# A change to a kernel

A Trainium2 kernel in raw Bass. Each change is traced through the code before it is run; then its result is given, and at the end why.

## The inputs

From the reference program:

~~~python
D_MODEL = 1024
BATCH = 1
SEQ = 256
DEPTH = 1
ATT_HEADS = 8
ATT_KV_HEADS = 2
ATT_HEAD_DIM = 64
ATT_GROUP = ATT_HEADS // ATT_KV_HEADS
WINDOW = 128
ATT_BLOCK = 128
RET_HEADS = 4
RET_KEY_DIM = 128
RET_VAL_DIM = 256
RET_CHUNK = 128
D_FF = -(-8 * D_MODEL // (3 * 256)) * 256
EPS = 1e-6
ATT_Q_W = ATT_HEADS * ATT_HEAD_DIM
ATT_KV_W = ATT_KV_HEADS * ATT_HEAD_DIM
RET_QK_W = RET_HEADS * RET_KEY_DIM
RET_V_W = RET_HEADS * RET_VAL_DIM
IN_WIDTHS = (ATT_Q_W, ATT_KV_W, ATT_KV_W, RET_QK_W, RET_QK_W, RET_V_W, RET_V_W, D_MODEL, D_MODEL)
D_IN = sum(IN_WIDTHS)
CHUNK = 64
MIX_A_WIDTH = D_MODEL // 2
MIX_B_WIDTH = D_MODEL - MIX_A_WIDTH
A_GROUPS = 8
A_GROUP_DIM = MIX_A_WIDTH // A_GROUPS
A_BLOCK = 128
B_HEADS = 8
B_HEAD_DIM = MIX_B_WIDTH // B_HEADS
B_LEFT_CHUNKS = 8
B_BAND = (B_LEFT_CHUNKS + 1) * CHUNK
REL_CLIP = 128
PEER_HEADS = 8
PEER_NKEYS = 128
PEER_EXPERTS = PEER_NKEYS * PEER_NKEYS
PEER_QDIM = 256
PEER_HALF = PEER_QDIM // 2
PEER_TOPK = 16
def setup_inputs(seed=0):
    out = dict(first_inputs(seed))
    for name, value in second_inputs(seed + 1).items():
        if name != "x":
            out[name + "_2"] = value
    return out
def setup_inputs(seed=0):
    import zlib
    import numpy as np
    out = dict(_drawn_inputs(seed))
    spreads = {}
    factors = {'norm_mix': 3.041,
     'att_sinks': 9.862,
     'ret_gn_gain': 6.869,
     'norm_ffn': 3.694,
     'ln_mix_g_2': 3.991,
     'gmlp_norm_g_2': 20.04,
     'q_norm_g_2': 8.0,
     'k_norm_g_2': 8.0,
     'rel_bias_2': 22.477,
     'ln_ffn_g_2': 64.0,
     'gmlp_b_s_2': 3.485}
    for name, (base, spread) in spreads.items():
        noise = np.random.default_rng([zlib.crc32(name.encode()), seed]).standard_normal(out[name].shape)
        drawn = base * np.exp(spread * noise) if base else spread * noise
        out[name] = __import__('jax').numpy.asarray(drawn.astype(out[name].dtype))
    for name, factor in factors.items():
        out[name] = (out[name] * factor).astype(out[name].dtype)
    return out
~~~

## The kernel

This version passes the check below. Parts that the changes do not touch are left out, as marked.

~~~python
import math
from contextlib import ExitStack
# ... lines 3 to 9 stand in the diff
    f32, f32r, u32 = mybir.dt.float32, mybir.dt.float32r, mybir.dt.uint32
    ALU, ACT, AX = mybir.AluOpType, mybir.ActivationFunctionType, mybir.AxisListType
    ds = bass.ds
    P = 128
    S, D = x.shape[1], x.shape[2]
    TB = S // P
    KD = D // P
    EPS = 1e-6
    MASKED = -1e30
# ... lines 19 to 21 left out
    FF = w_gate.shape[2]
    IN2 = w_in_2.shape[2]
    HALF = D // 2
# ... lines 25 to 27 left out
    CHUNK = 512
    AQ, AK, AV, RQ, RKO, RVO = 0, 512, 640, 768, 1280, 1792
    RG, GA, GR = 2816, 3840, 4864
    IN1 = w_in.shape[2]
# ... lines 32 to 39 left out
        at, first = 0, {}
# ... lines 41 to 51 left out
                     ("norm4_00", 1), ("norm4_10", 1), ("mixed_11", 1), ("norm4_01", 1), ("norm4_11", 1))
    MM = numbered(("s_att", 6), ("ret_s", 4), ("o_att", 2), ("ret_state", 2), ("ret_o", 4),
                  ("s_band", 6), ("o_band_0", 1), ("gate", 2), ("o_band_1", 1), ("first_s", 1), ("second_s", 1), ("s_0_1", 1),
                  ("s_1", 2), ("s_2", 2), ("s_3", 2))
    RS = numbered(("norm1", 1), ("ret", 1), ("norm2", 2), ("final", 2), ("band", 1), ("gate", 1), ("norm4", 2))
    NORM = numbered(("norm2", 1), ("norm3", 1), ("norm4", 1))
    HEAD_Q = CHUNK // 2
    M_SECOND = C_OUT2 + 1
    FILLED_FIRST, FILLED_SECOND = C_OUT2 + 3, C_OUT2 + 4
# ... lines 61 to 72 stand in the diff
            return ctx.enter_context(nc.sbuf_tensor(name, shape, dt))
        def sem(name):
            return ctx.enter_context(nc.semaphore(name))
        RAW, BIG, ARENA = 4 * 2048, TB * IN1 + 512, 12288
        AT_RAW = 0
# ... lines 78 to 90 stand in the diff
        uv_at = [AT_BIG + 2 * D * i for i in range(4)] + [AT_ARENA + 8192, AT_SPARE, AT_BIG + 10240, AT_ARENA + 2048]
        uv_ring = [at(f"uv_ring{i}", uv_at[i], [P, 2 * D]) for i in range(RING)]
        proj = at("proj", AT_BIG, [P, TB, IN1])
        proj2 = at("proj2", AT_BIG, [P, TB, IN2])
        ffn_row = at("ffn_row", AT_BIG + 2048, [P, D])
        mix2_row = at("mix2_row", AT_BIG + 3072, [P, D])
        rel_toep = at("rel_toep", AT_BIG + TB * IN2, [P, HEADS, 256])
        final_row = at("final_row", AT_BIG + 7168, [P, D])
        peer_row = at("peer_row", AT_BIG + 10240, [P, D])
# ... lines 100 to 103 left out
        qT = at("qT", AT_ARENA + 6144, [HD, HEADS, S])
        kT = at("kT", AT_ARENA + 8192, [HD, KV_HEADS, S])
        ret_qk = at("ret_qk", AT_ARENA + 8704, [P, RH, 2, S])
        attT = [at("attT_hi", AT_ARENA + 10752, [P, 4, S], f32r), at("attT_lo", AT_ARENA, [P, 4, S], f32r)]
        ret_s = xn[:, 0, :].rearrange("p (h c i) -> p h c i", h=RH, c=TB)
        state = xn[:, 1, :].rearrange("p (h v) -> p h v", h=RH)
        ffT = [at("ffT_hi", AT_ARENA, [P, 22, S], f32r), at("ffT_lo", AT_ARENA + 22 * S, [P, 22, S], f32r)]
        ff_rows = xn[:, 0, :].rearrange("p (a b n) -> p a b n", a=2, b=TB)
        ff_silu = xn[:, 1, :].rearrange("p (a b n) -> p a b n", a=2, b=TB)
        kT2 = at("kT2", AT_ARENA + 8192, [HD, HEADS, S])
        sq = at("sq", AT_ARENA + 10240, [P, D])
        qp = at("qp", AT_ARENA, [P, TB, CHUNK])
        qpT = at("qpT", AT_ARENA + 1024, [P, 4, S])
        out2_split = [[at(f"out2_{name}{q}", place, [P, 1024], f32r) for q, place in enumerate(places)] for name, places in (
            ("hi", (AT_BIG + 5120, AT_BIG + 6144, AT_BIG + 7168, AT_SPARE)),
            ("lo", (AT_ARENA + 8192, AT_ARENA + 9216, AT_SPARE + 1024, AT_ARENA)))]
        first_split = [[at(f"first_{name}{q}", place, [P, 2, HEAD_Q], f32r) for q, place in enumerate(places)] for name, places in (
            ("hi", [AT_ARENA + 6144 + 512 * q for q in range(4)]),
            ("lo", (AT_ARENA + 3072, AT_ARENA + 3584, AT_BIG + 11264, AT_BIG + 11776)))]
# ... lines 123 to 129 stand in the diff
        age = sb("age", [P, P])
        q_pos = sb("q_pos", [P, P])
        k_age = sb("k_age", [P, 1])
        decay_t = at("decay_t", AT_SPARE, [P, RH, P])
        decay_q = at("decay_q", AT_SPARE + 512, [P, RH, P])
        decay_k = sb("decay_k", [P, RH])
        sinks = sb("sinks", [P, HEADS])
        iota16 = sb("iota16", [P, TOPK])
        ws_t = at("ws_t", AT_SPARE + 1024, [P, 8, P])
# ... lines 139 to 151 left out
        T = AT_BIG + 8192
        tk_work = at("tk_work", T, [P, 2 * P])
        tk_rest = at("tk_rest", T + 256, [P, 2 * P])
        cand = at("cand", T + 512, [P, TOPK * TOPK])
        cand_rest = at("cand_rest", T + 768, [P, TOPK * TOPK])
        hit = at("hit", T + 1024, [P, TOPK, TOPK])
        expert = at("expert", T + 1280, [P, TB * PEER_HEADS, TOPK], u32)
        diag = [at(f"diag{i}", T + 1536 + 128 * i, [P, P]) for i in range(4)]
# ... lines 160 to 168 left out
        neg_best = [sb(f"neg_best{i}", [P, 1]) for i in range(2)]
        g_exp = [sb(f"g_exp{i}", [P, TOPK]) for i in range(2)]
        g_sum = [sb(f"g_sum{i}", [P, 1]) for i in range(2)]
        g_inv = sb("g_inv", [P, 1])
        g_soft = [sb(f"g_soft{i}", [P, TOPK]) for i in range(2)]
        hid = [sb(f"hid{i}", [P, TOPK]) for i in range(2)]
        hid_g = [sb(f"hid_g{i}", [P, TOPK]) for i in range(2)]
        wgt = [sb(f"wgt{i}", [P, TOPK]) for i in range(2)]
        gemm = [ctx.enter_context(nc.psum_tensor(f"gemm{i}", [P, CHUNK], f32)) for i in range(4)]
# ... lines 178 to 186 stand in the diff
        out2_hi_ready, out2_lo_ready = sem("out2_hi_ready"), sem("out2_lo_ready")
        first_hi_ready, first_lo_ready = sem("first_hi_ready"), sem("first_lo_ready")
        w_used = sem("w_used")
        g_filled = [sem("g_filled0"), sem("g_filled1")]
        g_free = [sem(f"g_free{i}") for i in range(4)]
        tr_hi = sem("tr_hi")
        tr_filled = sem("tr_filled")
        tr_out = [sem("tr_out0"), sem("tr_out1")]
        mm_filled = sem("mm_filled")
        mm_out = [sem("mm_out0"), sem("mm_out1")]
        consts_made, decay_made, decay_masked = sem("consts_made"), sem("decay_made"), sem("decay_masked")
        var_ready, sd_ready = sem("var_ready"), sem("sd_ready")
        normed = sem("normed")
        squared = sem("squared")
        final_ready = sem("final_ready")
        max_ready, exp_done, probs_ready = sem("max_ready"), sem("exp_done"), sem("probs_ready")
        sink_ready = sem("sink_ready")
        ret_kd_ready, ret_qd_ready, ret_ready = sem("ret_kd_ready"), sem("ret_qd_ready"), sem("ret_ready")
        merged_ready, ff_silu_ready = sem("merged_ready"), sem("ff_silu_ready")
        gate_v_ready, gated_ready, qk_normed = sem("gate_v_ready"), sem("gated_ready"), sem("qk_normed")
        rel_filled, rel_stored, rel_loaded = sem("rel_filled"), sem("rel_stored"), sem("rel_loaded")
        expert_ready, best_ready, gexp_done = sem("expert_ready"), sem("best_ready"), sem("gexp_done")
        row_free, row_dotted = sem("row_free"), sem("row_dotted")
        row_landed = [sem(f"row_landed{i}") for i in range(RING)]
        keys_landed = sem("keys_landed")
        v_landed = [sem("v_landed0"), sem("v_landed1")]
        half_added = sem("half_added")
        soft_ready, gelu_done, wgt_done, diag_ready = sem("soft_ready"), sem("gelu_done"), sem("wgt_done"), sem("diag_ready")
        out_ready, stored = sem("out_ready"), sem("stored")
        dve_held = sem("dve_held")
        dve_step, pool_step = sem("dve_step"), sem("pool_step")
# ... lines 218 to 237 left out
        def query_raw(n, q, cols):
            return raw[:, (C_QUERY + n) % 2, q // 2, (q % 2) * 1024:(q % 2 + 1) * 1024].rearrange("p (k n) -> p k n", k=2)[:, :, cols]
# ... lines 240 to 242 left out
            return w_split[i][:, q, :].rearrange("p (k n) -> p k n", k=2)
        FIRST_COLS = slice(0, HEAD_Q)
        QUERY_COLS = [slice(HEAD_Q, CHUNK)] + 3 * [slice(0, CHUNK)]
        def job_of(name, n):
            return (n % 2, n // 2) if name in NORM else (n // 2, n % 2)
        SQUARES = numbered(("norm1", 4), ("norm2", 4), ("final", 8), ("gate", 2), ("norm4", 4))
        ALL_SQUARES = SQUARES["norm4"] + 4
        IN2_COLS = [D, D + CHUNK, HALF, 2 * D, 0]
        @block.sync
# ... lines 252 to 267 stand in the diff
            def load(c, par, w, at, k_tiles=KD, width=CHUNK, halves=range(2)):
                kh = k_tiles // 2
                for half in halves:
                    half_free(c, half)
                    sp.dma_start(raw[:, par, half, 0:kh * width].rearrange("p (k n) -> p k n", k=kh),
                                 w.rearrange("(k p) n -> p k n", p=P)[:, half * kh:(half + 1) * kh, ds(at, width)]).then_inc(w_landed[par][half], 16)
            def load_ff(c, par, at):
                for half in range(2):
                    half_free(c, half)
                    dst = raw[:, par, half, :].rearrange("p (k n) -> p k n", k=KD // 2)
                    for off, w in ((0, w_gate[0]), (256, w_up[0])):
                        sp.dma_start(dst[:, :, off:off + 256], w.rearrange("(k p) n -> p k n", p=P)[:, half * 4:half * 4 + 4, ds(at, 256)]
                                     ).then_inc(w_landed[par][half], 16)
            def load_down(c, par, kk):
                for half in range(2):
                    half_free(c, half)
# ... lines 284 to 292 stand in the diff
            for n in range(2):
                load(C_ATT + n, n, w_att_o[0], n * CHUNK, k_tiles=4)
            for n in range(2):
                load(C_RET + n, n, w_ret_o[0], n * CHUNK)
            for n in range(2):
                load(C_OUT + n, n, w_out[0], n * CHUNK)
            with sp.Fori(0, 5) as i:
                for j in range(2):
                    load_ff(i * 2 + (C_FF + j), j, i * 512 + 256 * j)
            load_ff(C_FF + 10, 0, 10 * 256)
            load_down(C_DOWN, 1, 0)
            with sp.Fori(0, 5) as i:
                for j in range(2):
                    load_down(i * 2 + (C_DOWN + 1 + j), j, i * 4 + (2 + 2 * j))
            for n in range(5):
                load(C_IN2 + n, n % 2, w_in_2[0], IN2_COLS[n])
            for n in range(2):
                load(C_OUT2 + n, (C_OUT2 + n) % 2, w_out_2[0], n * CHUNK)
            load(C_QUERY, 1, peer_w_query_2[0], 0)
            def load_query(n, half):
                sp.dma_start(raw[:, (C_QUERY + n) % 2, half, :].rearrange("p (k n) -> p k n", k=KD // 2),
                             peer_w_query_2[0].rearrange("(k p) n -> p k n", p=P)[:, half * 4:half * 4 + 4, n * CHUNK:(n + 1) * CHUNK]
                             ).then_inc(w_landed[(C_QUERY + n) % 2][half], 16)
            for half in range(2):
                sp.wait_ge(out2_lo_ready, 2 * half + 2)
                load_query(1, half)
            for half in range(2):
                sp.wait_ge(first_lo_ready, 2 * half + 2)
                sp.wait_ge(lo_ready, 4 * M_SECOND + 2 * half + 2)
                load_query(2, half)
            for half in range(2):
                sp.wait_ge(lo_ready, 4 * (M_SECOND + 1) + 2 * half + 2)
                load_query(3, half)
            sp.wait_ge(out_ready, 1)
            sp.dma_start(out[0, 0:P, :], xn[:, 0, :]).then_inc(stored, 16)
            for n in range(2):
                sp.wait_ge(out_ready, n + 2)
                sp.dma_start(out[0, P:2 * P, n * CHUNK:(n + 1) * CHUNK], xn[:, 1, n * CHUNK:(n + 1) * CHUNK]).then_inc(stored, 16)
            sp.wait_ge(stored, 16 * 3)
        @block.gpsimd
        def _(pool):
            me = Steps(pool, pool_step)
            me.link(nc.gpsimd.memset(ident[:], 0.0))
            nc.gpsimd.affine_select(out=ident[:], in_=ident[:], compare_op=ALU.not_equal, fill=1.0, base=0,
                                    pattern=[[-1, P]], channel_multiplier=1).then_inc(ident_made, 1)
            nc.gpsimd.iota(age[:], pattern=[[1, P]], base=0, channel_multiplier=-1, allow_small_or_imprecise_dtypes=True).then_inc(consts_made, 1)
            nc.gpsimd.iota(q_pos[:], pattern=[[1, P]], base=1, channel_multiplier=0, allow_small_or_imprecise_dtypes=True).then_inc(consts_made, 1)
            nc.gpsimd.iota(k_age[:], pattern=[[0, 1]], base=P - 1, channel_multiplier=-1, allow_small_or_imprecise_dtypes=True).then_inc(consts_made, 1)
            nc.gpsimd.iota(iota16[:], pattern=[[1, TOPK]], base=0, channel_multiplier=0, allow_small_or_imprecise_dtypes=True).then_inc(consts_made, 1)
            me.put(nc.gpsimd.iota(neg_dist[:], pattern=[[1, 2 * P]], base=-P, channel_multiplier=-1, allow_small_or_imprecise_dtypes=True))
            me.settle()
            me.link(nc.gpsimd.affine_select(out=neg_dist[:], in_=neg_dist[:], compare_op=ALU.is_ge, fill=MASKED, base=P,
# ... lines 345 to 350 stand in the diff
            nc.gpsimd.affine_select(out=decay_t[:], in_=decay_t[:], compare_op=ALU.is_ge, fill=0.0, base=0,
                                    pattern=[[0, RH], [1, P]], channel_multiplier=-1).then_inc(decay_masked, 1)
            pool.wait_ge(rel_filled, 1)
            pool.dma_start(rel_dram[:], rel_ext[:]).then_inc(rel_stored, 16)
            pool.wait_ge(rel_stored, 16)
            pool.wait_ge(tr_filled, TR["merged"] + 4)
            pool.dma_start(ws_t[:], gmlp_ws_t).then_inc(aux_landed, 16)
            pool.dma_start(ffn_row[:], norm_ffn[0].partition_broadcast(P)).then_inc(ffn_landed, 16)
            pool.dma_start(rel_toep[:], bass.AP(tensor=rel_dram, offset=P, ap=[[1, P], [512, HEADS], [1, 256]])).then_inc(late_landed, 16)
# ... lines 360 to 371 left out
            for n in range(TB * PEER_HEADS):
                pool.wait_ge(expert_ready, n + 1)
                for k in range(TOPK):
# ... lines 375 to 382 left out
                    nc.gpsimd.indirect_dma_start(
                        out=uv_ring[k % RING][:, 0:(2 * D if whole else D)], out_offset=None, in_=peer_uv,
                        in_offset=bass.IndirectOffsetOnAxis(ap=expert[:, n, k:k + 1], axis=0),
                    ).then_inc(row_landed[k % RING], 16)
            for k in range(APART, TOPK):
                nc.gpsimd.indirect_dma_start(
                    out=uv_ring[k % RING][:, D:2 * D], out_offset=None, in_=peer_uv,
                    element_offset=D, in_offset=bass.IndirectOffsetOnAxis(ap=expert[:, LAST, k:k + 1], axis=0),
                ).then_inc(v_landed[k - APART], 16)
        @block.scalar
        def _(act):
            nc.scalar.preload_act_table(ACT.Sqrt)
            def hi(prev, par, landed_at, n=1024, quarters=range(4)):
                for q in quarters:
                    if q % 2 == (prev is None and q < 2):
                        act.wait_ge(w_landed[par][q // 2], landed_at)
# ... lines 399 to 403 left out
                    if prev is None and q == 0:
                        act.wait_ge(w_first, 16)
                    nc.scalar.activation(w_split[0][:, q, 0:n], raw[:, par, q // 2, (q % 2) * n:(q % 2 + 1) * n], ACT.Copy).then_inc(hi_ready, 1)
            def hi_at(c, **kw):
                hi(c - 1, c % 2, landed(c), **kw)
            def squares(b, half, spill=None):
                cols = slice(half * CHUNK, (half + 1) * CHUNK)
                nc.scalar.activation(junk[:, 4 + 2 * b + half if spill is None else spill, :], x_sb[:, b, cols], ACT.Square, scale=D ** -0.5,
# ... lines 412 to 421 left out
            def root(name, width):
                act.wait_ge(var_ready, RS[name] + 1)
                nc.scalar.activation(sd[:, 0:width], var[:, 0:width], ACT.Sqrt).then_inc(sd_ready, 1)
            def tile_out(c, par, b, dst, func=ACT.Copy, scale=1.0, width=CHUNK):
                act.wait_ge(g_filled[b], c + 1)
                nc.scalar.activation(dst, gemm[2 * par + b][:, 0:width], func, scale=scale).then_inc(g_free[2 * par + b], 1)
            def chunk_out(c, par, dst, func=ACT.Copy, scale=1.0, width=CHUNK):
                for b in range(TB):
                    tile_out(c, par, b, dst(b), func, scale(b), width)
# ... lines 431 to 435 left out
            def tr_out_copy(n, dst, rows=P, scale=1.0, tiles=4):
                act.wait_ge(tr_filled, n + 1)
                nc.scalar.activation(dst, trb[n % 2][0:rows, :].rearrange("p (k t) -> p k t", k=tiles), ACT.Copy, scale=scale).then_inc(tr_out[n % 2], 1)
# ... lines 439 to 441 left out
            def hi_columns(name, jobs=range(4), dst=hT[0], gain=None):
                for n in jobs:
# ... lines 444 to 446 left out
                    if gain is None:
                        nc.scalar.activation(dst[:, 4 * half:4 * half + 4, b * P:(b + 1) * P],
                                             trb[t % 2][:].rearrange("p (k t) -> p k t", k=4), ACT.Copy).then_inc(tr_hi, 1)
                    else:
                        for k in range(4):
                            ins = nc.scalar.activation(dst[:, 4 * half + k, b * P:(b + 1) * P], trb[t % 2][:, k * P:(k + 1) * P], ACT.Copy,
                                                       scale=gains[:, gain + 4 * half + k:gain + 4 * half + k + 1])
                        ins.then_inc(tr_hi, 1)
            def one_hi_columns(name, half, b):
                t = TR[name]
                act.wait_ge(tr_filled, t + 1)
                nc.scalar.activation(hT[0][:, 4 * half:4 * half + 4, b * P:(b + 1) * P], trb[t % 2][:].rearrange("p (k t) -> p k t", k=4),
                                     ACT.Copy).then_inc(tr_hi, 1)
            def norm_behind(name, c):
                residual_in(c, 0)
                hi_at(c + 1, quarters=(0, 1))
                hi_columns(name, (0, 1))
                hi_at(c + 1, quarters=(2, 3))
                squares(0, 1)
                residual_in(c, 1)
                hi_columns(name, (2, 3))
# ... lines 468 to 486 stand in the diff
            for h in range(RH):
                nc.scalar.activation(decay_q[:, h, :], q_pos[:], ACT.Exp, scale=log_decay[h])
                nc.scalar.activation(decay_k[:, h:h + 1], k_age[:], ACT.Exp, scale=log_decay[h])
                nc.scalar.activation(decay_t[:, h, :], age[:], ACT.Exp, scale=log_decay[h]).then_inc(decay_made, 1)
            hi_at(2)
            chunk_out(1, 1, lambda b: proj[:, b, AK:AK + 256], scale=scale_of(SC_MIX), width=256)
            hi_at(3)
            chunk_out(2, 0, lambda b: proj[:, b, RQ:RQ + CHUNK], scale=scale_of(SC_MIX))
# ... lines 495 to 519 left out
            for b in range(TB):
                t = TR["att"] + b
                act.wait_ge(tr_filled, t + 1)
                nc.scalar.activation(attT[0][:, :, b * P:(b + 1) * P], trb[t % 2][:].rearrange("p (k t) -> p k t", k=4), ACT.Copy).then_inc(tr_hi, 1)
# ... lines 524 to 530 left out
            hi_columns("ret", gain=G_RET)
# ... lines 532 to 549 left out
            def ff_hi(f, par):
                p = (TR["ff"] + par) % 2
                act.wait_ge(tr_filled, f + (TR["ff"] + 1))
                nc.scalar.activation(ffT[0][:, ds(f * 2, 2), :].rearrange("p k t -> p (k t)"), trb[p][:], ACT.Copy).then_inc(tr_hi, 1)
# ... lines 554 to 576 left out
            def squares_of(b, half, at, ready, count):
                act.wait_ge(ready, count)
                nc.scalar.activation(junk[:, at + 2 * b + half, :], x_sb[:, b, half * CHUNK:(half + 1) * CHUNK], ACT.Square,
                                     scale=D ** -0.5, accum_out=ss[:, at + 2 * b + half:at + 2 * b + half + 1]).then_inc(squared, 1)
# ... lines 581 to 599 left out
            def key_columns(b):
                for n in (4 * b + 2, 4 * b + 3):
                    tr_out_copy(TR["qk_band"] + n, kT2[:, 4 * (n % 2):4 * (n % 2) + 4, b * P:(b + 1) * P], rows=HD, scale=gains[0:HD, G_K:G_K + 1])
# ... lines 603 to 610 left out
            for b in range(TB):
                act.wait_ge(g_free[b], (C_IN2 + 2) // 2 + 1)
                nc.scalar.activation(xn[:, b, 0:HALF], proj2[:, b, HALF:D], ACT.Square, accum_out=ss[:, b:b + 1]).then_inc(squared, 1)
# ... lines 614 to 626 left out
            def out2_hi(quarters):
                for q in quarters:
                    act.wait_ge(w_landed[0][q // 2], landed(C_OUT2 + 1))
                    nc.scalar.activation(out2_split[0][q][:], raw[:, 0, q // 2, (q % 2) * 1024:(q % 2 + 1) * 1024], ACT.Copy).then_inc(out2_hi_ready, 1)
            def first_hi(quarters):
                for q in quarters:
                    act.wait_ge(w_landed[1][q // 2], landed(C_QUERY))
                    nc.scalar.activation(first_split[0][q][:], query_raw(0, q, FIRST_COLS), ACT.Copy).then_inc(first_hi_ready, 1)
            def query_hi(n, quarters):
                for q in quarters:
                    act.wait_ge(w_landed[(C_QUERY + n) % 2][q // 2], landed(C_QUERY + n))
# ... lines 638 to 673 left out
            def first_query():
# ... lines 675 to 679 left out
                for i, turned in enumerate((age, q_pos)):
                    ins = nc.scalar.activation(turned[:], trb[t % 2][:, i * P:(i + 1) * P], ACT.Copy)
# ... lines 682 to 688 left out
            def second_columns():
                t = TR["second_q"]
                act.wait_ge(tr_filled, t + 1)
                nc.scalar.activation(qpT[:, 2:4, 0:P], trb[t % 2][:, 0:2 * P].rearrange("p (k t) -> p k t", k=2), ACT.Copy).then_inc(tr_out[t % 2], 1)
# ... lines 693 to 727 left out
            def weigh(n, par, b, exp_next=True, after={}):
                act.wait_ge(soft_ready, n + 1)
                for k in range(TOPK):
# ... lines 731 to 739 left out
                    nc.scalar.activation(diag[k % 4][:], ident[:], ACT.Copy, scale=wgt[par][:, k:k + 1]).then_inc(diag_ready, 1)
# ... lines 741 to 766 left out
        def _(dve):
# ... lines 768 to 774 left out
            def lo_at(c, **kw):
                lo(c - 1, c % 2, **kw)
            def lo_columns(name, jobs=range(4), gain=None):
                for n in jobs:
# ... lines 779 to 781 left out
                    if gain is None:
                        V.tensor_tensor(hT[1][:, 4 * half:4 * half + 4, b * P:(b + 1) * P], trb[t % 2][:].rearrange("p (k t) -> p k t", k=4),
                                        hT[0][:, 4 * half:4 * half + 4, b * P:(b + 1) * P].bitcast(f32), ALU.subtract).then_inc(tr_out[t % 2], 1)
                    else:
                        for k in range(4):
                            g = gain + 4 * half + k
                            ins = V.scalar_tensor_tensor(out=hT[1][:, 4 * half + k, b * P:(b + 1) * P], in0=trb[t % 2][:, k * P:(k + 1) * P],
                                                         scalar=gains[:, g:g + 1], in1=hT[0][:, 4 * half + k, b * P:(b + 1) * P].bitcast(f32),
                                                         op0=ALU.mult, op1=ALU.subtract)
                        ins.then_inc(tr_out[t % 2], 1)
            def one_lo_columns(name, half, b):
                t = TR[name]
                dve.wait_ge(tr_hi, SPLIT[name] + 1)
                cols = slice(b * P, (b + 1) * P)
                V.tensor_tensor(hT[1][:, 4 * half:4 * half + 4, cols], trb[t % 2][:].rearrange("p (k t) -> p k t", k=4),
                                hT[0][:, 4 * half:4 * half + 4, cols].bitcast(f32), ALU.subtract).then_inc(tr_out[t % 2], 1)
# ... lines 798 to 800 left out
            def inverse_root(at, width, job, dst=None, done=None):
                dve.wait_ge(sd_ready, job + 1)
                r, t, v = rstd[:, at:at + width], newton[:, at:at + width], var[:, at:at + width]
                me.link(V.reciprocal(r, sd[:, at:at + width]))
                if width == 1:
# ... lines 806 to 818 left out
            def variance(name, b):
                dve.wait_ge(squared, SQUARES[name] + (4 if b else 2 if name == "norm4" else 3))
                V.tensor_scalar(var[:, b:b + 1], ss[:, 2 * b:2 * b + 1], ss[:, 2 * b + 1:2 * b + 2], EPS, ALU.add, ALU.add).then_inc(var_ready, 1)
            def gained(b, half, row):
                cols = slice(half * CHUNK, (half + 1) * CHUNK)
                V.tensor_tensor(xn[:, b, cols], x_sb[:, b, cols], row[:, cols], ALU.mult).then_inc(normed, 1)
            for q in range(4):
                for k in (2 * q, 2 * q + 1):
                    dve.wait_ge(xt_hi, k + 1)
# ... lines 828 to 838 stand in the diff
                    t = TR["q_att"] + n
                    copy_out_tr(t, qT[:, 4 * four:4 * four + 4, b * P:(b + 1) * P], trb[t % 2][0:HD, :].rearrange("p (h t) -> p h t", h=4))
            query_heads((0, 1))
            dve.wait_ge(rel_loaded, 16)
            me.put(V.tensor_copy(rel_ext[:, 0:127], rel_ext[:, 127:128].to_broadcast([HEADS, 127])))
            V.tensor_copy(rel_ext[:, 127 + REL:512], rel_ext[:, 126 + REL:127 + REL].to_broadcast([HEADS, 512 - 127 - REL])).then_inc(rel_filled, 1)
            lo_at(2)
            query_heads((2, 3))
            lo_at(3, quarters=(0,))
            t = TR["k_att"]
            copy_out_tr(t, kT[:].rearrange("p h t -> p (h t)"), trb[t % 2][0:HD, :])
# ... lines 850 to 856 left out
            dve.wait_ge(sinks_landed, 16)
# ... lines 858 to 869 left out
            def row_max(b, jobs_out):
                for p in range(2):
                    dve.wait_ge(mm_out[p], (MM["s_att"] + jobs_out) // 2)
                me.link(V.tensor_reduce(mx[:, b, :], probs_of[b], axis=AX.X, op=ALU.max))
# ... lines 874 to 896 left out
            for h in range(RH):
# ... lines 898 to 901 left out
                copy_out_tr(t, ret_qk[:, h, :, :].rearrange("p a t -> p (a t)"), trb[t % 2][:])
# ... lines 903 to 928 left out
            for b in range(TB):
                t = TR["att"] + b
                dve.wait_ge(tr_hi, SPLIT["att"] + b + 1)
                V.tensor_tensor(attT[1][:, :, b * P:(b + 1) * P], trb[t % 2][:].rearrange("p (k t) -> p k t", k=4),
# ... lines 933 to 956 left out
            lo_columns("ret", gain=G_RET)
# ... lines 958 to 1015 left out
            def ff_lo(f, par):
                p = (TR["ff"] + par) % 2
                dve.wait_ge(tr_hi, f + (SPLIT["ff"] + 1))
                V.tensor_tensor(ffT[1][:, ds(f * 2, 2), :].rearrange("p k t -> p (k t)"), trb[p][:],
# ... lines 1020 to 1041 left out
            dve.wait_ge(aux_landed, 16)
# ... lines 1043 to 1051 left out
            def times_gain(b):
                for n in range(2):
                    cols = slice(n * CHUNK, (n + 1) * CHUNK)
                    V.tensor_tensor(x_sb[:, b, cols], x_sb[:, b, cols], final_row[:, cols], ALU.mult).then_inc(final_ready, 1)
# ... lines 1056 to 1082 left out
            for b in range(TB):
                qk = proj2[:, b, D:2 * D]
                me.link(V.tensor_tensor(sq[:], qk, qk, ALU.mult))
                me.link(V.tensor_reduce(ss[:, 16 * b:16 * b + 16], sq[:].rearrange("p (h d) -> p h d", d=HD), axis=AX.X, op=ALU.add))
            V.tensor_scalar(var[:, 0:32], ss[:, 0:32], 1.0 / HD, EPS, ALU.mult, ALU.add).then_inc(var_ready, 1)
            inverse_root(0, 32, RS["band"])
            for b in range(TB):
                qk = proj2[:, b, D:2 * D].rearrange("p (h d) -> p h d", d=HD)
                V.tensor_tensor(qk, qk, rstd[:, 16 * b:16 * b + 16].unsqueeze(2).to_broadcast([P, 16, HD]), ALU.mult).then_inc(qk_normed, 1)
            def query_band(b):
                for n in (4 * b, 4 * b + 1):
                    t, four = TR["qk_band"] + n, n % 2
                    dve.wait_ge(tr_filled, t + 1)
                    V.tensor_scalar(qT[:, 4 * four:4 * four + 4, b * P:(b + 1) * P], trb[t % 2][0:HD, :].rearrange("p (h t) -> p h t", h=4),
                                    gains[0:HD, G_Q:G_Q + 1], HD_SCALE, ALU.mult, ALU.mult).then_inc(tr_out[t % 2], 1)
# ... lines 1098 to 1104 left out
            def band_max(b, jobs_out):
# ... lines 1106 to 1109 left out
                me.link(V.tensor_reduce(mx[:, b, :], probs_of[b], axis=AX.X, op=ALU.max))
# ... lines 1111 to 1124 left out
            for b in range(TB):
                V.scalar_tensor_tensor(out=proj2[:, b, HALF:D], in0=proj2[:, b, HALF:D], scalar=rstd[:, b:b + 1], in1=gate_row[:],
# ... lines 1127 to 1131 left out
            def band_out(b):
# ... lines 1133 to 1136 left out
                V.tensor_tensor(proj2[:, b, D:D + HALF].rearrange("p (h d) -> p h d", h=HEADS), mmb[m % 2][:].rearrange("p (h d) -> p h d", h=HEADS),
                                den[:, b, :].unsqueeze(2).to_broadcast([P, HEADS, HD]), ALU.mult).then_inc(mm_out[m % 2], 1)
            def gate_out(n):
                m = MM["gate"] + n
                dve.wait_ge(mm_filled, MM["gate"] + 2)
                for b in range(TB):
                    ins = V.tensor_tensor(proj2[:, b, HALF + 4 * n * HD:HALF + 4 * (n + 1) * HD].rearrange("p (g c) -> p g c", g=4),
                                          mmb[m % 2][:].rearrange("p (g b c) -> p g b c", g=4, b=TB)[:, :, b, :],
                                          gains[:, G_BS + 4 * n:G_BS + 4 * n + 4].unsqueeze(2).to_broadcast([P, 4, HD]), ALU.add)
# ... lines 1146 to 1149 left out
            def gated(b):
# ... lines 1151 to 1153 left out
                V.tensor_tensor(proj2[:, b, 0:HALF], proj2[:, b, 0:HALF], proj2[:, b, HALF:D], ALU.mult).then_inc(gated_ready, 1)
# ... lines 1155 to 1215 left out
            def select(n, par, scores=(), part=range(4), loaded=False):
# ... lines 1217 to 1232 left out
                if 3 in part:
# ... lines 1234 to 1236 left out
                    for a in range(2):
# ... lines 1238 to 1240 left out
                        me.link(V.tensor_reduce(picked[:, a, :], hit[:], axis=AX.X, op=ALU.add))
                    me.link(V.scalar_tensor_tensor(out=eidx_f[:], in0=picked[:, 0, :], scalar=float(NKEYS), in1=picked[:, 1, :], op0=ALU.mult, op1=ALU.add))
                    V.tensor_copy(expert[:, ds(n, 1), :].rearrange("p a k -> p (a k)"), eidx_f[:]).then_inc(expert_ready, 1)
            def dots(n, par, b, rows):
                for k in rows:
                    dve.wait_ge(row_landed[k % RING], n * 32 + 16 * (k // RING + 1))
                    u_row = uv_ring[k % RING][:, 0:D]
                    V.tensor_tensor_reduce(out=u_row, in0=u_row, in1=xn[:, b, :], scale=1.0, scalar=0.0, op0=ALU.mult,
# ... lines 1249 to 1261 left out
            def first_tile_out():
                dve.wait_ge(row_free, RING + ROWS)
                for n in range(2):
                    cols = slice(n * CHUNK, (n + 1) * CHUNK)
                    ins = V.tensor_tensor(xn[:, 0, cols], gemm[n][:], x_sb[:, 0, cols], ALU.add)
# ... lines 1267 to 1269 left out
            def last_tile_out():
                for n in range(2):
# ... lines 1272 to 1275 left out
                    cols = slice(n * CHUNK, (n + 1) * CHUNK)
                    V.tensor_tensor(xn[:, 1, cols], gemm[2 + n][:], x_sb[:, 1, cols], ALU.add).then_inc(out_ready, 1)
# ... lines 1278 to 1305 left out
        def _(pe):
            def tr_bank(n):
                if n >= 2:
                    pe.wait_ge(tr_out[n % 2], n // 2)
                return trb[n % 2]
# ... lines 1311 to 1318 left out
            def turn(n, sources, rows=P):
                bank = tr_bank(n)
                for i, src in enumerate(sources):
                    last = nc.tensor.transpose(bank[0:rows, i * P:i * P + src.shape[0]], src, ident[0:src.shape[0], 0:src.shape[0]])
                last.then_inc(tr_filled, 1)
            def three(bank, act_k, w, b, first, last):
                cols = slice(b * P, (b + 1) * P)
                nc.tensor.matmul(bank, act_k[0][:, cols], w[0], start=first, stop=False)
                nc.tensor.matmul(bank, act_k[0][:, cols], w[1], start=False, stop=False)
                return nc.tensor.matmul(bank, act_k[1][:, cols], w[0], start=False, stop=last)
# ... lines 1329 to 1333 left out
            def product(c, par, free_at, lhs=hT, k_tiles=KD, width=CHUNK, before={}, ready=None, by_tile=False):
                per = k_tiles // 4
                for q, b in [(q, b) for b in range(TB) for q in range(4)] if by_tile else [(q, b) for q in range(4) for b in range(TB)]:
# ... lines 1337 to 1344 left out
                    for j in range(per):
                        k = q * per + j
                        last = three(gemm[2 * par + b][:, 0:width], [a[:, k, :] for a in lhs],
                                     [w[:, q, j * width:(j + 1) * width] for w in w_split], b, k == 0, k == k_tiles - 1)
# ... lines 1349 to 1356 left out
            def columns_ready(name):
                def wait(q, b):
                    if q % 2 == 0:
                        tr_ready(TR[name] + [n for n in range(4) if job_of(name, n) == (q // 2, b)][0])
                return wait
            def norm_columns(name, b):
                def rows(n, half, b):
                    pe.wait_ge(normed, 4 * NORM[name] + n + 1)
                    return xn[:, b, half * CHUNK:(half + 1) * CHUNK]
# ... lines 1366 to 1373 stand in the diff
                for n in jobs:
                    b, four = n // 2, n % 2
                    turn(TR["q_att"] + n, [proj[:, b, AQ + (4 * four + i) * HD:AQ + (4 * four + i + 1) * HD] for i in range(4)], rows=HD)
            def turn_key_heads():
                for b in range(TB):
                    pe.wait_ge(g_free[2 + b], 1)
                turn(TR["k_att"], [proj[:, b, AK + g * HD:AK + (g + 1) * HD] for g in range(KV_HEADS) for b in range(TB)], rows=HD)
            def scores(name, keys, jobs=range(6)):
# ... lines 1382 to 1400 left out
            product_at(1, width=256, before={(2, 0): lambda: turn_query_heads((0, 1))})
# ... lines 1402 to 1480 left out
            def ff_rows_turned(i, par):
# ... lines 1482 to 1485 left out
                for fk in range(2):
                    for b in range(TB):
                        at = fk * S + b * P
                        last = nc.tensor.transpose(trb[p][:, at:at + P], ff_rows[:, par, b, fk * P:(fk + 1) * P], ident[:])
# ... lines 1490 to 1515 left out
            def turn_band(b, is_k):
                if not is_k:
                    pe.wait_ge(qk_normed, b + 1)
                for four in range(2):
                    at = D + HALF * is_k + 4 * four * HD
# ... lines 1521 to 1532 left out
            def band_values(b, heads=range(HEADS)):
# ... lines 1534 to 1539 left out
                for h in heads:
                    for kb in range(b + 1):
                        last = nc.tensor.matmul(bank[:, h * HD:(h + 1) * HD], probs_t[:, (h if b == 0 else 8 + 2 * h + kb), :],
                                                proj2[:, kb, 2 * D + h * HD:2 * D + (h + 1) * HD], start=(kb == 0), stop=(kb == b))
# ... lines 1544 to 1554 left out
            def mixed_columns(half, b):
# ... lines 1556 to 1559 left out
                turn(TR[f"mixed_{half}{b}"], [proj2[:, b, D * half + i * P:D * half + (i + 1) * P] for i in range(4)])
            def norm4_columns(half, b):
                pe.wait_ge(normed, 4 * NORM["norm4"] + 2 * b + half + 1)
                turn(TR[f"norm4_{half}{b}"], [xn[:, b, half * CHUNK + i * P:half * CHUNK + (i + 1) * P] for i in range(4)])
# ... lines 1564 to 1659 left out
            def add_rows(b, i, begin=False, end=False, after={}):
                for k in range(TOPK):
# ... lines 1662 to 1665 left out
                    for n in range(2):
                        last = nc.tensor.matmul(gemm[2 * b + n][:], diag[k % 4][:], uv_ring[k % RING][:, D + n * CHUNK:D + (n + 1) * CHUNK],
# ... lines 1668 to 1685 left out
            add_rows(0, 2, after={0: part(2, 1, 0), 2: part(2, 2, 0), 4: part(2, 3, 0), 6: turned(2, 0), 8: scored(2, 0), 10: part(2, 0, 1), 13: part(2, 1, 1)})
            add_rows(0, 3, after={0: part(2, 2, 1), 3: part(2, 3, 1), 6: turned(2, 1), 8: scored(2, 1), 12: part(3, 0, 0), 14: part(3, 1, 0)})
            add_rows(0, 4, after={0: part(3, 2, 0), 2: part(3, 3, 0), 5: turned(3, 0), 7: scored(3, 0), 9: part(3, 0, 1), 12: part(3, 1, 1)})
            add_rows(0, 5, after={0: part(3, 2, 1), 3: part(3, 3, 1), 6: turned(3, 1), 8: scored(3, 1)})
            add_rows(0, 6)
            add_rows(0, PEER_HEADS - 1, end=True)
            for b in range(TB):
                pe.wait_ge(g_free[2 + b], FREED_SECOND[b] + 3)
            add_rows(1, 0, begin=True)
# ... lines 1695 to 1701 stand in the diff
    import numpy as np
    import concourse.bacc as bacc
    from concourse.bass_utils import run_bass_kernel_spmd
# ... lines 1705 to 1715 stand in the diff
        a = np.ascontiguousarray(laid[name])
        arrays[f"in_{name}"] = a
        args.append(nc.dram_tensor(f"in_{name}", a.shape, mybir.dt.from_np(a.dtype), kind="ExternalInput").ap())
    out = nc.dram_tensor("out", inputs["x"].shape, mybir.dt.float32, kind="ExternalOutput").ap()
    two_block_kernel(nc, *args, out)
    result = run_bass_kernel_spmd(nc, [arrays], core_ids=[0])
    return result.results[0]["out"]
~~~

## The check

Each version is built for the chip and then run in the instruction-level simulator with its race detector on. The run must end, and the outputs must be finite and agree with the reference within bounds. A version can fail by a data race, a semaphore race, a deadlock, NaN or inf, wrong values, a read of memory that it has not written, or a refusal by the build. The simulator fills memory that was never written with NaN and refuses most reads of bytes that still belong to an earlier tile. The race detector takes semaphore waits and drains, with what follows from them, as order. Queue order serves between TensorE's matmuls and transposes, except in the row-tile case below; on another engine it does not order a compute instruction's write after an earlier compute instruction's read, whatever the distance. It also counts as data races, when nothing orders them, two engines on one PSUM bank and 32-partition quadrant, reads included; two matmuls from different row tiles of one tiling mode into one bank and quadrant; and two Pool instructions in which different Q7 cores both read or both write the same 16 partitions, the cores being counted from each operand's start partition. A wait on an engine's compute instruction covers its earlier compute instructions. Most reads of SBUF or PSUM bytes last written under another tensor's name are refused, padding included.

## Change 1, to the kernel above

~~~diff
--- before.py
+++ after.py
@@ -3,7 +3,7 @@
 import concourse.bass as bass
 from concourse import mybir
 def two_block_kernel(
-    nc, x, x_t, gain_cols, w_in, att_sinks, w_att_o, w_ret_o, w_out, norm_ffn, w_gate, w_up, w_down,
+    nc, x, x_t, w_in, att_sinks, w_att_o, w_ret_o, w_out, norm_ffn, w_gate, w_up, w_down,
     final_norm, ln_mix_g_2, w_in_2, gmlp_norm_g_2, gmlp_ws_t, rel_bias_2,
     w_out_2, ln_ffn_g_2, peer_w_query_2, peer_keys_t, peer_uv, out,
 ):
@@ -61,12 +61,13 @@
     FREED_OUT2 = [(C_OUT2 + 1) // 2 + 1, C_OUT2 // 2 + 1]
     FREED_SECOND = [FREED_OUT2[1] + 2, FREED_OUT2[1] + 1]
     SCORE_JOBS = [(0, 0, 4), (0, 4, 4), (1, 0, 2), (1, 2, 2), (1, 4, 2), (1, 6, 2)]
-    G_RET, G_BS, G_Q, G_K, G_MIX, G_COLS = 0, 8, 16, 17, 18, 26
+    G_RET, G_BS, G_Q, G_K, G_MIX, G_COLS = 0, 8, 16, 17, 18, 32
     SC_MIX, SC_AQ, SC_FFN, SC_FINAL, SC_IN2, SC_PEER, SC_COLS = 0, 2, 4, 6, 8, 10, 12
     SCALES = numbered(("norm1", 1), ("norm2", 2), ("final", 1), ("norm4", 2))
     RING = 8
     ROWS = PEER_HEADS * TOPK
     APART = TOPK - 2
+    WARM = 24
     ctx = ExitStack()
     with ctx:
         def sb(name, shape, dt=f32):
@@ -78,13 +79,16 @@
         AT_BIG = AT_RAW + RAW
         AT_ARENA = AT_BIG + BIG
         AT_SPARE = AT_ARENA + ARENA
-        SLAB = AT_SPARE + 2 * D
+        AT_GAINS = AT_SPARE + 2 * D
+        SLAB = AT_GAINS + G_COLS + TB * D
         slab_at = nc.sbuf_base + (-nc.sbuf_base) % 32
         ctx.enter_context(nc.sbuf_tensor("slab", [P, SLAB], f32))
         def at(name, offset, shape, dt=f32):
             return nc.alloc_sbuf_tensor_at(name, shape, dt, offset=slab_at + 4 * offset)
         x_sb = sb("x_sb", [P, TB, D])
-        xn = sb("xn", [P, TB, D])
+        xn = at("xn", AT_GAINS + G_COLS, [P, TB, D])
+        gains = at("gains", AT_GAINS, [P, G_COLS])
+        gains_xT = at("gains_xT", AT_GAINS, [P, G_COLS + TB * D])
         hT = [sb("hT_hi", [P, KD, S], f32r), sb("hT_lo", [P, KD, S], f32r)]
         w_split = [sb("w_hi", [P, 4, 1024], f32r), sb("w_lo", [P, 4, 1024], f32r)]
         raw = at("raw", AT_RAW, [P, 2, 2, 2048])
@@ -123,7 +127,6 @@
         keys_t = at("keys_t", AT_ARENA + 10240, [P, HP, P])
         peer_sc = at("peer_sc", AT_ARENA + 4096, [P, TB * PEER_HEADS, 2 * P])
         ident = sb("ident", [P, P])
-        gains = sb("gains", [P, G_COLS])
         scales = sb("scales", [P, SC_COLS])
         xT = xn[:].rearrange("p a b -> p (a b)").rearrange("p (k t) -> p k t", k=KD)
         neg_dist = sb("neg_dist", [P, 2 * P])
@@ -178,9 +181,9 @@
         trb = [ctx.enter_context(nc.psum_tensor(f"trb{i}", [P, CHUNK], f32)) for i in range(2)]
         mmb = [ctx.enter_context(nc.psum_tensor(f"mmb{i}", [P, CHUNK], f32)) for i in range(2)]
         x_landed, ident_made = [sem("x_landed0"), sem("x_landed1")], sem("ident_made")
-        gains_landed, aux_landed, sinks_landed = sem("gains_landed"), sem("aux_landed"), sem("sinks_landed")
+        aux_landed, sinks_landed = sem("aux_landed"), sem("sinks_landed")
         ffn_landed, late_landed = sem("ffn_landed"), sem("late_landed")
-        xt_landed, w_first = [sem("xt_landed0"), sem("xt_landed1")], sem("w_first")
+        xt_landed, w_first = [sem(f"xt_landed{i}") for i in range(3)], sem("w_first")
         xt_hi, xt_split, scale_ready, ws_masked = sem("xt_hi"), sem("xt_split"), sem("scale_ready"), sem("ws_masked")
         w_landed = [[sem(f"w_landed{p}{h}") for h in range(2)] for p in range(2)]
         hi_ready, lo_ready = sem("hi_ready"), sem("lo_ready")
@@ -252,16 +255,17 @@
         def _(sp):
             def load_x(b):
                 sp.dma_start(x_sb[:, b, :], x[0, b * P:(b + 1) * P, :]).then_inc(x_landed[b], 16)
-            sp.dma_start(gains[:], gain_cols).then_inc(gains_landed, 16)
             def load_xt(piece, k, n):
-                sp.dma_start(xT[:, k:k + n, :], x_t[:, k:k + n, :]).then_inc(xt_landed[piece], 16)
+                cols = slice(G_COLS + k * S if k else 0, G_COLS + (k + n) * S)
+                sp.dma_start(gains_xT[:, cols], x_t[:, cols]).then_inc(xt_landed[piece], 16)
             def load_first(k, landed):
                 sp.dma_start(raw[:, 0, 0, k * CHUNK:(k + 2) * CHUNK].rearrange("p (k n) -> p k n", k=2),
                              w_in[0].rearrange("(k p) n -> p k n", p=P)[:, k:k + 2, 0:CHUNK]).then_inc(landed, 16)
             load_xt(0, 0, 2)
             load_first(0, w_first)
-            load_xt(1, 2, 6)
+            load_xt(1, 2, 2)
             load_first(2, w_landed[0][0])
+            load_xt(2, 4, 4)
             def half_free(c, half):
                 if not (isinstance(c, int) and c < 2):
                     sp.wait_ge(lo_ready, (c - 2) * 4 + (2 * half + 2))
@@ -284,9 +288,9 @@
                     sp.dma_start(raw[:, par, half, 0:D].unsqueeze(1),
                                  w_down[0].rearrange("(k p) n -> p k n", p=P)[:, ds(kk + half, 1), :]).then_inc(w_landed[par][half], 16)
             load(0, 0, w_in[0], 0, halves=(1,))
+            load(1, 1, w_in[0], AK, width=256)
             for b in range(TB):
                 load_x(b)
-            load(1, 1, w_in[0], AK, width=256)
             with sp.Fori(0, 5) as i:
                 for j in range(2):
                     load(i * 2 + (2 + j), j, w_in[0], i * (2 * CHUNK) + (RQ + j * CHUNK))
@@ -345,6 +349,7 @@
                                             pattern=[[-1, 2 * P]], channel_multiplier=1))
             nc.gpsimd.affine_select(out=neg_dist[:], in_=neg_dist[:], compare_op=ALU.is_gt, fill=MASKED, base=0,
                                     pattern=[[1, 2 * P]], channel_multiplier=-1).then_inc(consts_made, 1)
+            pool.wait_ge(w_landed[0][1], 16)
             pool.dma_start(rel_ext[:, 127:127 + REL], rel_bias_2[0]).then_inc(rel_loaded, 16)
             pool.dma_start(sinks[:], att_sinks[0].partition_broadcast(P)).then_inc(sinks_landed, 16)
             pool.wait_ge(decay_made, RH)
@@ -468,19 +473,18 @@
                 root_of(name, 0)
                 squares(1, 1)
                 root_of(name, 1)
-            act.wait_ge(gains_landed, 16)
             for q in range(4):
-                if q < 2:
+                if q < 3:
                     act.wait_ge(xt_landed[q], 16)
                 for k in (2 * q, 2 * q + 1):
                     nc.scalar.activation(hT[0][:, k, :], xT[:, k, :], ACT.Copy, scale=gains[:, G_MIX + k:G_MIX + k + 1]).then_inc(xt_hi, 1)
                 hi(None, 0, landed(0), quarters=(q,))
+            hi_at(1, n=512)
             for b in range(TB):
                 act.wait_ge(x_landed[b], 16)
                 for half in range(2):
                     squares(b, half)
             root("norm1", TB)
-            hi_at(1, n=512)
             scaled("norm1", 1)
             chunk_out(0, 0, lambda b: proj[:, b, AQ:AQ + CHUNK], scale=scale_of(SC_AQ))
             act.wait_ge(consts_made, 5)
@@ -828,11 +832,11 @@
                     V.scalar_tensor_tensor(out=hT[1][:, k, :], in0=xT[:, k, :], scalar=gains[:, G_MIX + k:G_MIX + k + 1],
                                            in1=hT[0][:, k, :].bitcast(f32), op0=ALU.mult, op1=ALU.subtract).then_inc(xt_split, 1)
                 lo(None, 0, quarters=(q,))
+            lo_at(1, n=512)
             dve.wait_ge(squared, SQUARES["norm1"] + 4)
             both_variances(0).then_inc(var_ready, 1)
             inverse_root(0, TB, RS["norm1"], dst=scales[:, SC_MIX:SC_MIX + TB])
             V.tensor_scalar(scales[:, SC_AQ:SC_AQ + TB], scales[:, SC_MIX:SC_MIX + TB], HD_SCALE, None, ALU.mult).then_inc(scale_ready, 1)
-            lo_at(1, n=512)
             def query_heads(jobs):
                 for n in jobs:
                     b, four = n // 2, n % 2
@@ -1366,8 +1370,10 @@
                 return lambda: columns(name, rows, (2 * b, 2 * b + 1))
             def first_columns(q, b):
                 pe.wait_ge(xt_split, 2 * q + 2)
+            pe.wait_ge(ident_made, 1)
+            for n in range(WARM):
+                nc.tensor.matmul(trb[0][:, 0:P], ident[:], ident[:], start=True, stop=True)
             product_at(0, ready=first_columns)
-            pe.wait_ge(ident_made, 1)
             def turn_query_heads(jobs):
                 for b in range(TB):
                     pe.wait_ge(g_free[b], 1)
@@ -1695,7 +1701,7 @@
             with pe.Fori(0, PEER_HEADS - 2) as i:
                 add_rows(1, i + 1)
             add_rows(1, PEER_HEADS - 1, end=True)
-NAMES = ["x", "x_t", "gain_cols", "w_in", "att_sinks", "w_att_o", "w_ret_o", "w_out", "norm_ffn", "w_gate", "w_up", "w_down",
+NAMES = ["x", "x_t", "w_in", "att_sinks", "w_att_o", "w_ret_o", "w_out", "norm_ffn", "w_gate", "w_up", "w_down",
          "final_norm", "ln_mix_g_2", "w_in_2", "gmlp_norm_g_2", "gmlp_ws_t", "rel_bias_2",
          "w_out_2", "ln_ffn_g_2", "peer_w_query_2", "peer_keys_t", "peer_uv"]
 def kernel(**inputs):
@@ -1705,11 +1711,12 @@
     laid = dict(inputs)
     laid["peer_keys_t"] = np.asarray(inputs["peer_sub_keys_2"])[0].reshape(16, 128, 128).transpose(2, 0, 1)
     laid["peer_uv"] = np.concatenate([np.asarray(inputs["peer_u_2"])[0], np.asarray(inputs["peer_v_2"])[0]], axis=1)
-    laid["x_t"] = np.asarray(inputs["x"])[0].reshape(256, 8, 128).transpose(2, 1, 0)
     laid["gmlp_ws_t"] = np.asarray(inputs["gmlp_w_s_2"])[0].transpose(2, 0, 1)
     head_gains = [np.pad(np.asarray(inputs[name]), ((0, 0), (0, 64))) for name in ("q_norm_g_2", "k_norm_g_2")]
-    laid["gain_cols"] = np.concatenate([np.asarray(inputs["ret_gn_gain"]).reshape(8, 128), np.asarray(inputs["gmlp_b_s_2"])[0], *head_gains,
-                                        np.asarray(inputs["norm_mix"]).reshape(8, 128)], axis=0).T
+    gain_cols = np.concatenate([np.asarray(inputs["ret_gn_gain"]).reshape(8, 128), np.asarray(inputs["gmlp_b_s_2"])[0], *head_gains,
+                                np.asarray(inputs["norm_mix"]).reshape(8, 128)], axis=0).T
+    x_t = np.asarray(inputs["x"])[0].reshape(256, 8, 128).transpose(2, 1, 0).reshape(128, 2048)
+    laid["x_t"] = np.concatenate([np.pad(gain_cols, ((0, 0), (0, 6))), x_t], axis=1)
     nc = bacc.Bacc("TRN2", target_bir_lowering=False, num_devices=1)
     arrays, args = {}, []
     for name in NAMES:
~~~

### Trace

1. Hunks in order.
- Signature: `gain_cols` dropped.
- `G_COLS` 26 to 32; `WARM = 24`.
- Slab grows by `G_COLS + TB * D`; `xn`, `gains` and the new `gains_xT` are placed with `at` from `AT_GAINS`.
- `sb("gains")` removed.
- `gains_landed` removed; `xt_landed` gets three semaphores.
- SP: gains DMA removed; `load_xt` writes `gains_xT` in three pieces.
- SP: `load(1, ...)` moves ahead of `load_x`.
- Pool: new `pool.wait_ge(w_landed[0][1], 16)`.
- ACT: `gains_landed` wait gone, `q < 3`, `hi_at(1)` ahead of the squares.
- DVE: `lo_at(1)` ahead of the `squared` wait.
- PE: `ident_made` wait moved up, 24 matmuls into `trb[0]`.
- Host: `NAMES` shortened; `x_t` becomes padded gains plus x transposed.

2. Layout. `AT_GAINS` = 8192 + 12288 + 12288 + 2048 = 34816 words, with `BIG` = 2·5888 + 512. `gains` covers words 0..31 from there, `xn` words 32..2079, `gains_xT` words 0..2079. `SLAB` = 36896 words, ending exactly with `xn`. `xn` and `gains` leave the `sb` allocations, so net growth is 6 words per partition. The offset of `xn` is 128 bytes past `AT_GAINS`, element aligned.

3. Host array. `gain_cols` has 8 + 8 + 1 + 1 + 8 = 26 columns, padded by 6 to 32. With 2048 columns of x this gives [128, 2080], the shape of `gains_xT`. Column 32 + k·256 + t holds x[t, k·128 + p], which is the position of `xT[p, k, t]`. The values sit at the right addresses, and the argument list matches `NAMES`.

4. The pieces, S = 256. The slice start parses as `(G_COLS + k*S) if k else 0`.
- Piece 0: k=0, n=2, columns 0:544 (gains, k-tiles 0 and 1).
- Piece 1: k=2, n=2, columns 544:1056.
- Piece 2: k=4, n=4, columns 1056:2080.
Every column is written once, and each semaphore gets one DMA of 16.

5. Waits for the pieces. ACT at q=0 waits `xt_landed[0]` and reads k=0,1 with gains columns 18,19. At q=1 it waits `[1]` and reads k=2,3. At q=2 it waits `[2]` and reads k=4,5. At q=3 it reads k=6,7, covered by the wait at q=2. The removed `gains_landed` wait is replaced by `xt_landed[0]`, since piece 0 carries the gains. DVE reads `xT` and `gains` after `dve.wait_ge(xt_hi, k + 1)`, which follows from ACT's waits. Timing is closed.

6. Under which name are those bytes written? The only writer under the name `gains_xT` is `sp.dma_start(gains_xT[:, cols], x_t[:, cols])`. The first reader is `nc.scalar.activation(hT[0][:, k, :], xT[:, k, :], ACT.Copy, scale=gains[:, G_MIX + k:G_MIX + k + 1])`. `xT` is `xn[:].rearrange(...)`, so it carries the name `xn`; the scale carries the name `gains`. Before the change the DMAs wrote `xT[...]` and `gains[:]` themselves. Now the three names are three separate `alloc_sbuf_tensor_at` calls over the same bytes. Does anything write `xn` or `gains` first? The diff removes the one DMA into `gains`, and no printed line writes it. The printed writes of `xn`, such as `gained` and the Square into `xn[:, b, 0:HALF]`, come later in their engines' programs, and this activation is the first printed compute of ACT. The check refuses most reads of bytes last written under another tensor's name. At q=0, k=0 the activation reads `xn` words 0..255 and `gains` column 18, both last written as `gains_xT`. This read is refused on every schedule.

7. Do the other aliases in the slab contradict this? `proj` is written by `chunk_out` before it is read, `ffn_row` and `rel_toep` by their own DMAs, `decay_t` by its Exp. Each printed alias gets a write under its own name first. `gains_xT` is the one name that is written and never read in the printed code.

8. Pool wait on `w_landed[0][1]`. The first increment is from `load(0, 0, w_in[0], 0, halves=(1,))`, reaching 16. The next comes from chunk 2 (j=0, parity 0), behind `half_free(2, 1)`, which waits `lo_ready >= 4`. Can a different increment meet the wait? The Trainium skill's page "DMA: Bandwidth & Descriptors" warns of this when two DMAs in flight share a semaphore. `lo_ready >= 4` needs the lo pass of quarter 3, which reads ACT's hi output, which waited for `w_landed[0][1]` at `landed(0)`. So the second DMA is issued only after the first landed, and the 16 come from the first alone. The bodies of `lo` and `landed` are left out. Nothing orders Pool's wait before the later increment, which leaves a possible semaphore finding; it cannot arise before the first activation, since chunk 2's DMA depends on it.

9. Cycle through Pool? Chunk 0's load has no `half_free` wait (c < 2). `ident_made` and `consts_made` are incremented before the new wait. The rel and sinks DMAs are only delayed.

10. Moved `hi_at(1)` and `lo_at(1)`. `hi_at(1)` needs `w_landed[1]`, now issued earlier, and by its `prev` argument the release of `w_split` after product 0; those lines are left out. Product 0 needs `xt_split` and the quarters of chunk 0, all emitted before the moved calls on ACT and DVE. It does not need the squares. `load_x` has no wait ahead of it on SP. `lo_at(1)` then waits on `hi_ready`, which ACT raises before the squares. No cycle appears in the printed lines.

11. Warm matmuls. They read `ident` [128, 128] f32 in SBUF after `pe.wait_ge(ident_made, 1)`, attached to the `affine_select`. Output is `trb[0][:, 0:128]`, 512 bytes inside one bank, each with `start=True`. The Trainium skill's page "TensorE: Matmul & The Clock Gate" states that matmuls start and end in program order, and these use the full array, one row tile. The next writer of `trb[0]` is a PE transpose, and readers wait on `tr_filled` of that later instruction, which covers the earlier ones. `gemm` banks are separate tensors. No conflict here.

12. Weighing. Shapes, slices, landing waits and the warm matmuls close. The pool wait leaves a possible semaphore finding, later in time. The name mismatch of step 6 is certain and is met at ACT's first activation, right after `xt_landed[0]` reaches 16. The forecast is a refused read of `xn` and `gains` bytes held under `gains_xT`.

Verdict before the run: it reads memory that it has not written, or goes out of bounds (chance of passing: 7 in 100).

### Result

The version read memory that it had not written, or went out of bounds.

~~~text
RuntimeError: Attempt to read data for sbuf tensor xn_49 (id: 8) accessed memory that's potentially conflicting with
  - gains_xT_51 (line 87, 
~~~

## Trying a fix

Step 6 of the trace found this fault. The message, cut after `line 87,`, refuses a read of `xn_49` because its bytes belong to `gains_xT_51`. The repair must make `xn`, `xT` and `gains` views of `gains_xT`, so that the merged DMA and every reader share one tensor.

~~~diff
--- before.py
+++ after.py
@@ -87,7 +87,7 @@
             return nc.alloc_sbuf_tensor_at(name, shape, dt, offset=slab_at + 4 * offset)
         x_sb = sb("x_sb", [P, TB, D])
-        xn = at("xn", AT_GAINS + G_COLS, [P, TB, D])
-        gains = at("gains", AT_GAINS, [P, G_COLS])
         gains_xT = at("gains_xT", AT_GAINS, [P, G_COLS + TB * D])
+        xn = gains_xT[:, G_COLS:G_COLS + TB * D].rearrange("p (a b) -> p a b", a=TB)
+        gains = gains_xT[:, 0:G_COLS]
         hT = [sb("hT_hi", [P, KD, S], f32r), sb("hT_lo", [P, KD, S], f32r)]
         w_split = [sb("w_hi", [P, 4, 1024], f32r), sb("w_lo", [P, 4, 1024], f32r)]
~~~

The DMAs and all readers now name `gains_xT`, with no address, slab size or wait changed. Later writes of `xn` cannot hand its bytes to another name. The printed uses only slice, rearrange, unsqueeze or `to_broadcast`, which views allow; a left-out use that needs a tensor handle is a risk. The Pool wait on `w_landed[0][1]` should hold, because chunk 2's increment is ordered after the counted ones. The reordered split of chunk 1 rests partly on left-out lines. A pass is likely. Chance of passing: 84 in 100.

The patched version passed the check.

The pass confirms that shared names satisfy the check; the patched version was not run on a chip. Addresses, transfers and waits stay as change 1 set them, so the program does the same and only the check is quiet. Nothing of the change is given up, and no other printed place needs mending. The forecast's remark on chunk 2 rests on the left-out body of `lo`. The refusal of a `gains` read was not tested alone.

## Why change 1 failed

The check's rule decides the case: most reads of bytes last written under another tensor's name are refused, this activation's among them, whatever their addresses and waits. Before the change, `load_xt` wrote `xT[:, k:k + n, :]` and a DMA wrote `gains[:]`, so each reader met its own name.

By the code only the checker objects: the addresses coincide, and each read follows its piece's `xt_landed` semaphore reaching 16, which the Trainium skill's page "DMA: Bandwidth & Descriptors" gives as all data landed.

The trace in hindsight. The forecast was right, and step 6 decided it. The last sentence of step 7 is false: `ws_t`, `rel_toep` and `ffn_row` are also written with no read printed. The sentence before it goes beyond the printed code: `final_row` is read in `times_gain` with no write of it printed. The forecast rests on neither. Step 8 goes too far in leaving a possible semaphore finding at `pool.wait_ge(w_landed[0][1], 16)`: an increment ordered after those that the wait counted is safe, and the step itself finds chunk 2's increment so ordered. That wait stands in the patched version, which passed. The moved `hi_at(1, n=512)` and `lo_at(1, n=512)` and the `WARM` matmuls stand there too, which settles steps 10 and 11 for the simulator. Steps 8 and 10 rested on the left-out bodies of `lo`, `landed` and the `prev` wait in `hi`; step 6's "first printed compute" and step 7 covered printed lines only.

To carry over. When a change merges loads into one DMA through a new tensor placed over existing ones, compare the name the DMA writes with the name used by every read that comes before those bytes are written again. Slices of one tensor share a name; separate `alloc_sbuf_tensor_at` calls over the same bytes do not.
